# A change to a kernel

A Trainium2 kernel in Tile for eight cores. Each change is traced through the code before it is run; then its result is given, and at the end why.

## The inputs

From the reference program:

~~~python
D_MODEL = 2048
BATCH = 1
SEQ = 512
DEPTH = 1
HEAD_DIM = D_MODEL // 16
N_HEADS_MOBA = 6
N_HEADS_FOX = 6
N_HEADS_MEM = 4
W_MOBA = N_HEADS_MOBA * HEAD_DIM
W_FOX = N_HEADS_FOX * HEAD_DIM
W_MEM = N_HEADS_MEM * HEAD_DIM
MIX_WIDTH = W_MOBA + W_FOX + W_MEM
IN_WIDTH = 4 * W_MOBA + 4 * W_FOX + N_HEADS_FOX + 2 * W_MEM
N_MEM = 256
MOBA_BLOCK = 256
MOBA_TOPK = 3
MOBA_Q_CHUNK = 16
FOX_Q_BLOCK = 128
T5_BUCKETS = 32
T5_MAX_DIST = 128
EPS = 1e-6
NEG = -1e30
kernel_name = "hybrid_moba_fox_memory_parallel_heads"
_drawn_inputs = setup_float32
def setup_float32(seed: int = 0) -> dict:
    key = jax.random.key(0)
    ks = jax.random.split(key, 11)
    f32 = jnp.float32
    x = jax.random.normal(ks[0], (BATCH, SEQ, D_MODEL), f32)
    mem = jax.random.normal(ks[1], (BATCH, N_MEM, D_MODEL), f32)
    w_in = jax.random.normal(ks[2], (DEPTH, D_MODEL, IN_WIDTH), f32) * D_MODEL ** -0.5
    b_forget = 2.0 + 0.5 * jax.random.normal(ks[3], (DEPTH, N_HEADS_FOX), f32)
    w_mem_kv = jax.random.normal(ks[4], (DEPTH, D_MODEL, 2 * W_MEM), f32) * D_MODEL ** -0.5
    w_out = jax.random.normal(ks[5], (DEPTH, MIX_WIDTH, D_MODEL), f32) * MIX_WIDTH ** -0.5
    g_pre = 1.0 + 0.1 * jax.random.normal(ks[6], (DEPTH, D_MODEL), f32)
    g_post = 1.0 + 0.1 * jax.random.normal(ks[7], (DEPTH, D_MODEL), f32)
    g_mem = 1.0 + 0.1 * jax.random.normal(ks[8], (DEPTH, D_MODEL), f32)
    rel_bias = 0.5 * jax.random.normal(ks[9], (N_HEADS_MOBA, T5_BUCKETS), f32)
    return {"x": x, "mem": mem, "w_in": w_in, "b_forget": b_forget, "w_mem_kv": w_mem_kv,
            "w_out": w_out, "g_pre": g_pre, "g_post": g_post, "g_mem": g_mem,
            "rel_bias": rel_bias}
def setup_float32(seed=0):
    import zlib
    import numpy as np
    out = dict(_drawn_inputs(seed))
    spreads = {}
    factors = {'g_mem': 2.897}
    for name, (base, spread) in spreads.items():
        noise = np.random.default_rng([zlib.crc32(name.encode()), seed]).standard_normal(out[name].shape)
        drawn = base * np.exp(spread * noise) if base else spread * noise
        out[name] = jnp.asarray(drawn.astype(out[name].dtype))
    for name, factor in factors.items():
        out[name] = (out[name] * factor).astype(out[name].dtype)
    return out
def setup_inputs():
    return {k: jnp.asarray(v).astype(jnp.bfloat16) for k, v in setup_float32(0).items()}
~~~

## The kernel

This version passes the check below. Lines that stand in the diff are not repeated here, as marked.

~~~python
import math
import numpy as np
import concourse.bass as bass
from concourse import mybir
from concourse.libnrt import PhysicalAddress, get_dma_mask_from_physical, logical_to_physical_core_id
BF16 = mybir.dt.bfloat16
F32 = mybir.dt.float32
ACT = mybir.ActivationFunctionType
ALU = mybir.AluOpType
S, D, DH = 512, 2048, 128
KT = D // 128
NT = S // 128
EPS = 1e-6
BIG = 1e30
SCALE = DH ** -0.5
NKEY = (256, 256, 384, 512)
GROUPS = [list(range(8))]
def input_shard_spec():
    return {}
def _bucket(d):
    n = max(d, 0)
    if n < 16:
        return n
    nf = np.float32(n)
    large = 16 + int(np.float32(np.log(nf / np.float32(16)) / np.float32(math.log(8.0))) * np.float32(16))
    return min(large, 31)
def _constants():
    import ml_dtypes
    bf = ml_dtypes.bfloat16
    ident = np.eye(128, dtype=np.float32)
    tri = np.tril(np.ones((128, 128)))
    maskd = np.where(tri > 0, 0.0, BIG)
    mask = np.zeros((128, 2, 256), np.float32)
    mask[:, 0, :128] = maskd
    mask[:, 0, 128:] = BIG
    mask[:, 1, 128:] = maskd
    selp = np.zeros((128, 2, 32), np.float32)
    for p in range(128):
        selp[p, 0, p % 16] = 1.0
        selp[p, 1, 16 + p % 16] = 1.0
    grp = (np.arange(128)[:, None] % 16 == np.arange(128)[None, :] % 16).astype(np.float32) / D
    ncum = np.zeros((128, 256), np.float32)
    ncum[:, :128] = -np.triu(np.ones((128, 128)))
    ncum[:, 128:] = -1.0
    strip = np.zeros((33, 768), np.float32)
    for m in range(768):
        d = 511 - m
        if d < 0:
# ... lines 49 to 67 stand in the diff
        tc.sbuf_pool(name="const", bufs=1) as const,
        tc.sbuf_pool(name="big", bufs=1) as big,
# ... lines 70 to 81 stand in the diff
        strip_c = const.tile([33, 768], BF16, name="strip_c")
        strip_s = const.tile([6, 768], BF16, name="strip_s")
# ... lines 84 to 97 stand in the diff
        xh = [[big.tile([128, 2, 1024], BF16, name=f"xh{h}{a}") for a in range(2)] for h in range(2)]
        wqa = big.tile([128, 8, 256], BF16, name="wqa")
        wqb = big.tile([128, 8, 256], BF16, name="wqb")
        wk = big.tile([128, KT, 256], BF16, name="wk")
        wv = big.tile([128, KT, 264], BF16, name="wv")
        wg = big.tile([128, KT, 256], BF16, name="wg")
        wo = big.tile([128, 2, D], BF16, name="wo")
        mn = big.tile([128, 2, D], BF16, name="mn")
        mT = big.tile([128, KT, 256], BF16, name="mT")
        hT = [big.tile([128, KT, 256], BF16, name=f"hT{h}") for h in range(2)]
        qT = [big.tile([128, 2, 256], BF16, name=f"qT{h}") for h in range(2)]
        kT = [big.tile([128, 2, 256], BF16, name=f"kT{h}") for h in range(2)]
        vt = [big.tile([128, 256], BF16, name=f"v{t}") for t in range(NT)]
        gate = [big.tile([128, 2, 256], F32, name=f"gate{h}") for h in range(2)]
        yT = [big.tile([128, 2, 128], BF16, name=f"yT{t}") for t in range(NT)]
        nbias = [big.tile([128, 2, NKEY[t]], F32, name=f"nbias{t}") for t in range(NT)]
        recv = [big.tile([128, D], BF16, name=f"recv{t}") for t in range(NT)]
        fin01 = big.tile([128, 8, 2, 256], BF16, name="fin01")
        fin2 = big.tile([128, 8, 256], BF16, name="fin2")
        fin3 = big.tile([128, 8, 256], BF16, name="fin3")
        bias_r = big.tile([128, 2, 640], BF16, name="bias_r")
        carry = big.tile([128, 2], F32, name="carry")
        rstd = [None] * 2
        bc = [big.tile([128, 256], F32, name=f"bc{h}") for h in range(2)]
        bcq = [big.tile([128, 256], F32, name=f"bcq{h}") for h in range(2)]
        def ld(dst, src, **kw):
            nc.sync.dma_start(out=dst, in_=src, **kw)
        def load_x(h, a, parts=1):
            w = 1024 // parts
            for i in range(parts):
                c = a * 1024 + i * w
                ld(xh[h][a][:, :, i * w:(i + 1) * w], x[0, h * 256:(h + 1) * 256, c:c + w].rearrange("(t p) d -> p t d", p=128))
        def cols(src, col, n, k0=0, k1=KT):
            return src[0, k0 * 128:k1 * 128, bass.ds(col, n)].rearrange("(k p) c -> p k c", p=128)
        load_x(0, 0, 2)
        nc.scalar.dma_start(out=ident, in_=id_d[:, :])
        nc.scalar.dma_start(out=grow[0:16, :], in_=g_pre[0, :].rearrange("(k p) -> k p", p=128))
        nc.scalar.dma_start(out=grow[16:32, :], in_=g_mem[0, :].rearrange("(k p) -> k p", p=128))
        nc.scalar.dma_start(out=strip_c[:], in_=strip_d[:, :])
        nc.vector.memset(relw[:], 1.0)
# ... lines 138 to 144 stand in the diff
        nc.gpsimd.memset(vt[3][:], 0.0)
        pid = nc.partition_id()
        i3 = pid % 3
        m2 = pid % 2
        is_mem = (9 - pid) >> 3
        is_fox = (pid + 3) >> 3
        def within(v, hi):
            return nc.s_assert_within(v, 0, hi, skip_runtime_bounds_check_because="sum of role offsets over the eight core indices")
# ... lines 153 to 178 stand in the diff
                for i in range(4):
                    k = a * 8 + kk + i
                    if kk:
                        nc.scalar.activation(out=dstT[:, k, :], in_=pt[:, i, :], func=ACT.Copy, scale=gT[:, g0 + k:g0 + k + 1])
                    else:
                        nc.vector.tensor_scalar(out=dstT[:, k, :], in0=pt[:, i, :], scalar1=gT[:, g0 + k:g0 + k + 1], scalar2=None, op0=ALU.mult)
        def mean_square_part(part, ms, a):
            junk = work.tile([128, 1024], BF16, name="junk", tag="junk", bufs=1)
# ... lines 187 to 213 stand in the diff
        def proj_scaled(w, src, bc, dst):
# ... lines 215 to 239 stand in the diff
                    nc.tensor.matmul(s[:, 256:n], lhsT=q, rhs=kT[1][:, h, :n - 256], start=True, stop=True, skip_group_check=True)
                sb = soft.tile([128, 512], F32, name="sb", tag="sb", bufs=2)
                nm = stat.tile([128, 1], F32, name="nm", tag="nm")
                nc.vector.tensor_tensor_reduce(out=sb[:, :n], in0=s[:, :n], in1=nbias[t][:, h, :], scale=1.0, scalar=3.0e38, op0=ALU.add, op1=ALU.min, accum_out=nm[:])
                p = soft.tile([128, 512], BF16, name="p", tag="p", bufs=3)
                sm = stat.tile([128, 1], F32, name="sm", tag="sm")
                nc.scalar.activation(out=p[:, :n], in_=sb[:, :n], func=ACT.Exp, bias=nm[:], scale=-1.0, accum_out=sm[:])
                ps.append((p, sm))
            return ps
        def normalise(t, ps):
            n = NKEY[t]
            res = []
            for p, sm in ps:
                rs = stat.tile([128, 1], F32, name="rs", tag="rs")
                nc.vector.reciprocal(rs[:], sm[:])
                pn = soft.tile([128, 512], BF16, name="pn", tag="pn")
                nc.vector.tensor_scalar(out=pn[:, :n], in0=p[:, :n], scalar1=rs[:], scalar2=None, op0=ALU.mult)
                res.append(pn)
            return res
        def p_transpose(t, pns):
# ... lines 260 to 266 stand in the diff
                    nc.scalar.copy(pT[:, h, :jn, :], pt[:, :jn, :])
                else:
                    nc.vector.tensor_copy(pT[:, h, :jn, :], pt[:, :jn, :])
# ... lines 270 to 276 stand in the diff
            nc.vector.scalar_tensor_tensor(out=yT[t][:], in0=o[:], scalar=0.5, in1=gate[t // 2][:, :, (t % 2) * 128:(t % 2 + 1) * 128], op0=ALU.mult, op1=ALU.mult)
# ... lines 278 to 284 stand in the diff
                    nc.scalar.copy(osb[:, c * 512:(c + 1) * 512], ps[:])
                else:
                    nc.vector.tensor_copy(osb[:, c * 512:(c + 1) * 512], ps[:])
# ... lines 288 to 294 stand in the diff
            junk = work.tile([128, 256], BF16, name="junk2", tag="junk2", bufs=1)
            ss = stat.tile([128, 1], F32, name="ss2", tag="ss2")
            nc.scalar.activation(out=junk[:], in_=po[:], func=ACT.Square, accum_out=ss[:])
# ... lines 298 to 304 stand in the diff
                nc.gpsimd.tensor_tensor(out=r2[:], in0=r2[:], in1=nhalf[:, 0:1], op=ALU.pow)
                nc.vector.scalar_tensor_tensor(out=dst, in0=og[:], scalar=r2[:], in1=xres[:, t, :], op0=ALU.mult, op1=ALU.add)
            return finish
        def gather_store(fin, sem, tiles, engines):
            flat = fin[:] if len(tiles) == 1 else fin[:].rearrange("p r a n -> p r (a n)")
            for arm in tc.SwitchCoreId([mybir.EngineType.Pool] + [e.engine for e in engines], n=512):
                rank = arm.logical % 8
                base = arm.logical - rank
                def mask_to_zero(r):
                    here = logical_to_physical_core_id(base + r, arm.node_id_4, trn_type="TRN2")
                    there = logical_to_physical_core_id(base, arm.node_id_4, trn_type="TRN2")
                    return get_dma_mask_from_physical(here, there), PhysicalAddress.from_phys(there, node_id=arm.node_id_4)
                if rank:
                    dma_mask, pa = mask_to_zero(rank)
                    cc.remote_dma(flat[:, rank, :], flat[:, 0, :], remote_sem=sem, pid=pa.pnc, routing_id=pa.rid, dma_engine_mask=dma_mask)
                else:
                    total = sum(bin(mask_to_zero(r)[0]).count("1") for r in range(1, 8))
                    cc.wait_inc(sem, total, acquire=[flat])
                    i = 0
                    for a, t in enumerate(tiles):
                        src = fin[:] if len(tiles) == 1 else fin[:, :, a, :]
                        dst = out[0, t * 128:(t + 1) * 128, :].rearrange("(r h) (c n) -> c h r n", r=8, c=8)
                        for c in range(8):
                            engines[i % len(engines)].dma_start(out=dst[c], in_=src[16 * c:16 * c + 16, :, :])
# ... lines 329 to 337 stand in the diff
                nc.scalar.copy(nbias[2][:, h, :], pb[:, 128:512])
                nc.vector.tensor_copy(nbias[3][:, h, :], pb[:])
        def bias_mem():
            for t in range(NT):
                nc.gpsimd.memset(nbias[t][:, :, 0:256], 0.0)
                if NKEY[t] > 256:
                    nc.gpsimd.memset(nbias[t][:, :, 256:], BIG)
        def fox_nlf(fz):
            az = stat.tile([128, 2, 2], F32, name="az", tag="az")
            nc.vector.tensor_scalar(out=az[:], in0=fz[:], scalar1=-1.0, scalar2=None, op0=ALU.mult)
            nc.vector.tensor_tensor(out=az[:], in0=az[:], in1=fz[:], op=ALU.max)
            nc.scalar.activation(out=az[:], in_=az[:], func=ACT.Exp, scale=-1.0)
            nc.scalar.activation(out=az[:], in_=az[:], func=ACT.Ln, bias=1.0)
            nlf = stat.tile([128, 2, 2], F32, name="nlf", tag="nlf")
# ... lines 352 to 365 stand in the diff
                nc.vector.tensor_copy(carry[:], psc[:, :, 255])
                for a in range(2):
                    for h in range(2):
                        nc.vector.tensor_tensor(out=nbias[a][:, h, :], in0=psc[:, h, :], in1=mask[:, a, :], op=ALU.add)
            else:
                for h in range(2):
                    nc.vector.scalar_tensor_tensor(out=nbias[2][:, h, 256:384], in0=psc[:, h, 0:128], scalar=carry[:, h:h + 1], in1=mask[:, 0, 0:128], op0=ALU.add, op1=ALU.add)
# ... lines 373 to 380 stand in the diff
        def scale_q(hf, pq):
# ... lines 382 to 388 stand in the diff
                strips()
            mean_square_part(xh[0][a], ms, a)
            for k in range(8 * a, 8 * a + 8):
# ... lines 392 to 500 stand in the diff
            gather_store(fin01, cc.sems[4], [0, 1], [nc.sync])
            values(3, pT3)
            out_proj(3)
            reduce_rows(2, fins[2])()
            gather_store(fin2, cc.sems[5], [2], [nc.sync])
            reduce_rows(3, fins[3])()
            gather_store(fin3, cc.sems[6], [3], [nc.sync, nc.scalar])
~~~

## The check

Each version is built for the chip and then run in the instruction-level simulator with its race detector on. The run must end, and the outputs must be finite and agree with the reference within bounds. A version can fail by a data race, a semaphore race, a deadlock, NaN or inf, wrong values, a read of memory that it has not written, or a refusal by the build. The simulator fills memory that was never written with NaN and refuses most reads of bytes that still belong to an earlier tile. Tile gives a tile its slot at its first write; tiles of one tag take their slots in the order in which the code first writes them, while other ready work may be reordered; a deadlock over slots is found when the kernel is built. The race detector takes semaphore waits and drains, with what follows from them, as order. Queue order serves between TensorE's matmuls and transposes, except in the row-tile case below; on another engine it does not order a compute instruction's write after an earlier compute instruction's read, whatever the distance. It also counts as data races, when nothing orders them, two engines on one PSUM bank and 32-partition quadrant, reads included; two matmuls from different row tiles of one tiling mode into one bank and quadrant; and two Pool instructions in which different Q7 cores both read or both write the same 16 partitions, the cores being counted from each operand's start partition. A wait on an engine's compute instruction covers its earlier compute instructions. Most reads of SBUF or PSUM bytes last written under another tensor's name are refused, padding included.

## Change 1, to the kernel above

~~~diff
--- before.py
+++ after.py
@@ -49,19 +49,20 @@
             strip[32, m] = BIG
         else:
             strip[_bucket(d), m] = -1.0
-    cb = np.concatenate([ident[::-1], mask.reshape(128, 512), selp.reshape(128, 64)], axis=1).astype(bf)
-    cf = np.concatenate([ident, grp, ncum], axis=1).astype(np.float32)
-    return ident.astype(bf), cb, cf, strip.astype(bf)
+    fox = np.concatenate([mask.reshape(128, 512), ncum], axis=1).astype(bf)
+    return ident.astype(bf), ident[::-1].astype(bf), fox, selp.reshape(128, 64).astype(bf), grp, strip.astype(bf)
 def kernel(tc, ins, outs):
     import contextlib
     nc = tc.nc
     out = outs[0]
     x, mem, w_in, w_kv, w_out = ins["x"], ins["mem"], ins["w_in"], ins["w_mem_kv"], ins["w_out"]
     g_pre, g_post, g_mem, rel_bias, b_forget = ins["g_pre"], ins["g_post"], ins["g_mem"], ins["rel_bias"], ins["b_forget"]
-    id_np, cb_np, cf_np, strip_np = _constants()
+    id_np, flip_np, fox_np, sel_np, grp_np, strip_np = _constants()
     id_d = nc.inline_tensor(id_np, name="id_const")
-    cb_d = nc.inline_tensor(cb_np, name="cb_const")
-    cf_d = nc.inline_tensor(cf_np, name="cf_const")
+    flip_d = nc.inline_tensor(flip_np, name="flip_const")
+    fox_d = nc.inline_tensor(fox_np, name="fox_const")
+    sel_d = nc.inline_tensor(sel_np, name="sel_const")
+    grp_d = nc.inline_tensor(grp_np, name="grp_const")
     strip_d = nc.inline_tensor(strip_np, name="strip_const")
     strip_scratch = nc.dram_tensor("strip_scratch", [6, 768], BF16)
     with (
@@ -70,12 +71,15 @@
         tc.sbuf_pool(name="work", bufs=2) as work,
         tc.sbuf_pool(name="soft", bufs=4) as soft,
         tc.sbuf_pool(name="stat", bufs=4) as stat,
-        tc.psum_pool(name="psA", bufs=3) as psA,
-        tc.psum_pool(name="psS", bufs=2) as psS,
-        tc.psum_pool(name="psT", bufs=2) as psT,
-        tc.psum_pool(name="psM", bufs=1) as psM,
+        tc.psum_pool(name="ps", bufs=1) as psum,
         tc.manual_schedule(),
     ):
+        turn = {"a": 0, "s": 0, "t": 0, "m": 0}
+        banks = {"a": 3, "s": 2, "t": 2, "m": 1}
+        def bank(kind, shape, dtype, name):
+            i = turn[kind] % banks[kind]
+            turn[kind] += 1
+            return psum.tile(shape, dtype, name=name, tag=f"{kind}{i}")
         ident_t = const.tile([128, 128], BF16, name="ident")
         ident = ident_t[:]
         relw = const.tile([33, 6], BF16, name="relw")
@@ -84,14 +88,17 @@
         grow = const.tile([32, 128], BF16, name="grow")
         gT = const.tile([128, 32], F32, name="gT")
         warm = const.tile([128, 512], BF16, name="warm")
-        ones_f = const.tile([128, 128], F32, name="ones_f")
+        ones_b = const.tile([128, 128], BF16, name="ones_b")
         nhalf = const.tile([128, 2], F32, name="nhalf")
-        cf = const.tile([128, 512], F32, name="cf")
-        identf, grpf, ncum = cf[:, 0:128], cf[:, 128:256], cf[:, 256:512]
-        cb = const.tile([128, 128 + 512 + 64], BF16, name="cb")
-        flip = cb[:, 0:128]
-        mask = cb[:, 128:640].rearrange("p (a n) -> p a n", a=2)
-        selp = cb[:, 640:704].rearrange("p (a n) -> p a n", a=2)
+        flip_t = const.tile([128, 128], BF16, name="flip")
+        flip = flip_t[:]
+        fox_t = const.tile([128, 768], BF16, name="fox_c")
+        mask = fox_t[:, 0:512].rearrange("p (a n) -> p a n", a=2)
+        ncum = fox_t[:, 512:768]
+        sel_t = const.tile([128, 64], BF16, name="selp")
+        selp = sel_t[:].rearrange("p (a n) -> p a n", a=2)
+        grp_t = const.tile([128, 128], F32, name="grp")
+        grpf = grp_t[:]
         bfg = const.tile([128, 2], BF16, name="bfg")
         gpost = const.tile([128, 256], BF16, name="gpost")
         xres = const.tile([128, NT, 256], BF16, name="xres")
@@ -138,7 +145,7 @@
         nc.scalar.dma_start(out=relw[0:32, :], in_=rel_bias[:, :].rearrange("o b -> b o"), allow_slow_non_contiguous=True)
         nc.vector.memset(warm[:], 0.0)
         nc.vector.memset(nhalf[:], -0.5)
-        nc.vector.memset(ones_f[:], 1.0)
+        nc.vector.memset(ones_b[:], 1.0)
         nc.scalar.activation(out=gT[:, 0:1], in_=nhalf[:, 0:1], func=ACT.Exp)
         nc.gpsimd.memset(kT[1][:], 0.0)
         nc.gpsimd.memset(vt[2][:], 0.0)
@@ -153,26 +160,24 @@
         qcol = within(i3 * 256 + is_mem * 6150 + is_fox * 3072, 6406)
         gcol = within(i3 * 256 + 2304 + is_mem * 4358 + is_fox * 3072, 6918)
         orow = within(i3 * 256 + is_mem * 1536 + is_fox * 768, 1792)
-        nc.gpsimd.dma_start(out=cf[:], in_=cf_d[:, :])
-        nc.gpsimd.dma_start(out=cb[:], in_=cb_d[:, :])
         nc.gpsimd.dma_start(out=bfg[:], in_=b_forget[0:1, bass.ds(i3 * 2, 2)].broadcast_to([128, 2]), allow_slow_non_contiguous=True)
         ld(wqa[:], cols(w_in, qcol, 256, 0, 8))
         load_x(0, 1)
         ld(wqb[:], cols(w_in, qcol, 256, 8, 16))
-        pw = psM.tile([128, 512], F32, name="pw", tag="m")
+        pw = bank("m", [128, 512], F32, "pw")
         for i in range(7):
             nc.tensor.matmul(pw[:], lhsT=warm[:, 0:128], rhs=warm[:], start=True, stop=True)
-        pg0 = psM.tile([128, 32], BF16, name="pg0", tag="m")
+        pg0 = bank("m", [128, 32], BF16, "pg0")
         nc.tensor.transpose(pg0[:], grow[:], ident[0:32, 0:32])
         nc.vector.tensor_copy(gT[:], pg0[:])
         def strips():
             for c in range(2):
-                pstrip = psS.tile([6, 512], F32, name="pstrip", tag="s")
+                pstrip = bank("s", [6, 512], F32, "pstrip")
                 nc.tensor.matmul(pstrip[:, :384], lhsT=relw[:], rhs=strip_c[:, c * 384:(c + 1) * 384], start=True, stop=True)
                 nc.vector.tensor_copy(strip_s[:, c * 384:(c + 1) * 384], pstrip[:, :384])
         def transpose_part(src, dstT, g0, a):
             for kk in range(0, 8, 4):
-                pt = psT.tile([128, 4, 256], BF16, name="pt", tag="pt")
+                pt = bank("t", [128, 4, 256], BF16, "pt")
                 for i in range(4):
                     for t in range(2):
                         nc.tensor.transpose(pt[:, i, t * 128:(t + 1) * 128], src[:, t, (kk + i) * 128:(kk + i + 1) * 128], ident)
@@ -187,27 +192,38 @@
             nc.scalar.activation(out=junk[:], in_=part[:, 0, :], func=ACT.Square, scale=D ** -0.5, accum_out=ms[:, a, 0:1])
             junk = work.tile([128, 1024], BF16, name="junkv", tag="junkv", bufs=1)
             nc.vector.tensor_tensor_reduce(out=junk[:], in0=part[:, 1, :], in1=part[:, 1, :], scale=1.0 / D, scalar=0.0, op0=ALU.mult, op1=ALU.add, accum_out=ms[:, a, 1:2])
-        def make_rstd(ms, name):
-            rstd = big.tile([128, 2], F32, name=f"rstd_{name}")
+        def make_rstd(ms, name, rstd=None):
+            if rstd is None:
+                rstd = big.tile([128, 2], F32, name=f"rstd_{name}")
             nc.gpsimd.tensor_tensor(out=rstd[:], in0=ms[:, 0, :], in1=ms[:, 1, :], op=ALU.add)
             nc.gpsimd.tensor_scalar(out=rstd[:], in0=rstd[:], scalar1=EPS, scalar2=None, op0=ALU.add)
             nc.gpsimd.tensor_tensor(out=rstd[:], in0=rstd[:], in1=nhalf[:], op=ALU.pow)
             return rstd
-        def make_bc(rstd, bc):
-            dg = work.tile([128, 256], F32, name="dg", tag="dg", bufs=1)
-            for t in range(2):
-                nc.vector.tensor_scalar(out=dg[:, t * 128:(t + 1) * 128], in0=identf, scalar1=rstd[:, t:t + 1], scalar2=None, op0=ALU.mult)
-            ps = psM.tile([128, 256], F32, name="psbc", tag="m")
-            nc.tensor.matmul(ps[:], lhsT=ones_f[:], rhs=dg[:], start=True, stop=True)
+        def split2(src, shape, name):
+            hi = stat.tile(shape, BF16, name=f"{name}_hi", tag=f"{name}_hi")
+            nc.vector.tensor_copy(hi[:], src)
+            lo = stat.tile(shape, F32, name=f"{name}_lo", tag=f"{name}_lo")
+            nc.vector.tensor_tensor(out=lo[:], in0=src, in1=hi[:], op=ALU.subtract)
+            hf = stat.tile(shape, F32, name=f"{name}_hf", tag=f"{name}_hf")
+            nc.vector.tensor_copy(hf[:], hi[:])
+            return hf, lo
+        def diag(rstd):
+            dg = work.tile([128, 2, 256], BF16, name="dg", tag="dg")
+            for i, part in enumerate(split2(rstd[:], [128, 2], "rs2")):
+                for t in range(2):
+                    nc.vector.tensor_scalar(out=dg[:, i, t * 128:(t + 1) * 128], in0=ident, scalar1=part[:, t:t + 1], scalar2=None, op0=ALU.mult)
+            return dg
+        def make_bc(dg, bc):
+            ps = bank("m", [128, 256], F32, "psbc")
+            for i in range(2):
+                nc.tensor.matmul(ps[:], lhsT=ones_b[:], rhs=dg[:, i, :], start=i == 0, stop=i == 1)
             nc.vector.tensor_copy(bc[:], ps[:])
-        def both(ap):
-            return ap[:].rearrange("p (o n) -> p o n", o=1).broadcast_to([128, 2, 256])
         def wslice(w, k, h):
             if w is None:
                 w, k = (wqa, k) if k < 8 else (wqb, k - 8)
             return w[:, k, h * 128:(h + 1) * 128]
         def proj_head(w, src, h):
-            ps = psA.tile([128, 256], F32, name="pproj", tag="psA")
+            ps = bank("a", [128, 256], F32, "pproj")
             for k in range(KT):
                 nc.tensor.matmul(ps[:], lhsT=wslice(w, k, h), rhs=src[:, k, :], start=k == 0, stop=k == KT - 1)
             return ps
@@ -215,25 +231,29 @@
             for h in range(2):
                 ps = proj_head(w, src, h)
                 nc.vector.tensor_tensor(out=dst[:, h, :], in0=ps[:], in1=bc[:], op=ALU.mult)
-        def proj_v(src, t, rstd, dst, forget=None):
+        def proj_v(src, rstd, dst, forget=None):
             n = 256 if forget is None else 258
-            ps = psA.tile([128, 512], F32, name="pvv", tag="psA")
-            for k in range(KT):
-                nc.tensor.matmul(ps[:, :n], lhsT=src[:, k, t * 128:(t + 1) * 128], rhs=wv[:, k, 0:n], start=k == 0, stop=k == KT - 1)
-            if forget is not None:
-                nc.vector.scalar_tensor_tensor(out=forget[:, :, t], in0=ps[:, 256:258], scalar=rstd[:, t:t + 1], in1=bfg[:], op0=ALU.mult, op1=ALU.add)
-            nc.scalar.activation(out=dst[:], in_=ps[:, :256], func=ACT.Copy, scale=rstd[:, t:t + 1])
+            ps = [bank("a", [128, 512], F32, "pvv"), bank("s", [128, 512], F32, "pvv")]
+            for a in range(2):
+                for t in range(2):
+                    for k in range(8 * a, 8 * a + 8):
+                        nc.tensor.matmul(ps[t][:, :n], lhsT=src[:, k, t * 128:(t + 1) * 128], rhs=wv[:, k, 0:n], start=k == 0, stop=k == KT - 1)
+            for t in range(2):
+                if forget is not None:
+                    nc.vector.scalar_tensor_tensor(out=forget[:, :, t], in0=ps[t][:, 256:258], scalar=rstd[:, t:t + 1], in1=bfg[:], op0=ALU.mult, op1=ALU.add)
+                nc.scalar.activation(out=dst[t][:], in_=ps[t][:, :256], func=ACT.Copy, scale=rstd[:, t:t + 1])
         def gate_evac(hf, h, ps):
             z = work.tile([128, 256], F32, name="z", tag="z")
             nc.vector.tensor_tensor(out=z[:], in0=ps[:], in1=bc[hf][:], op=ALU.mult)
             th = work.tile([128, 256], F32, name="th", tag="th")
             nc.scalar.activation(out=th[:], in_=z[:], func=ACT.Tanh, scale=0.5)
-            nc.vector.scalar_tensor_tensor(out=gate[hf][:, h, :], in0=th[:], scalar=1.0, in1=z[:], op0=ALU.add, op1=ALU.mult)
+            nc.gpsimd.tensor_scalar(out=th[:], in0=th[:], scalar1=1.0, scalar2=None, op0=ALU.add)
+            nc.gpsimd.tensor_tensor(out=gate[hf][:, h, :], in0=th[:], in1=z[:], op=ALU.mult)
         def scores(t):
             n, hf = NKEY[t], t // 2
             ps = []
             for h in range(2):
-                s = psS.tile([128, 512], F32, name="s", tag="s")
+                s = bank("s", [128, 512], F32, "s")
                 q = qT[hf][:, h, (t % 2) * 128:(t % 2 + 1) * 128]
                 nc.tensor.matmul(s[:, :256], lhsT=q, rhs=kT[0][:, h, :], start=True, stop=True)
                 if n > 256:
@@ -260,7 +280,7 @@
             jn = NKEY[t] // 128
             pT = work.tile([128, 2, 4, 128], BF16, name="pT", tag="pT")
             for h in range(2):
-                pt = psT.tile([128, 4, 128], BF16, name="ptp", tag="pt")
+                pt = bank("t", [128, 4, 128], BF16, "ptp")
                 for j in range(jn):
                     nc.tensor.transpose(pt[:, j, :], pns[h][:, j * 128:(j + 1) * 128], ident)
                 if h:
@@ -270,7 +290,7 @@
             return pT
         def values(t, pT):
             jn = NKEY[t] // 128
-            o = psA.tile([128, 2, 128], F32, name="pv", tag="psA")
+            o = bank("a", [128, 2, 128], F32, "pv")
             for h in range(2):
                 for j in range(jn):
                     nc.tensor.matmul(o[:, h, :], lhsT=vt[j][:, h * 128:(h + 1) * 128], rhs=pT[:, h, j, :], start=j == 0, stop=j == jn - 1, skip_group_check=True)
@@ -278,7 +298,7 @@
         def out_proj(t):
             osb = work.tile([128, D], BF16, name="osb", tag="osb")
             for c in range(4):
-                ps = psA.tile([128, 512], F32, name="po", tag="psA")
+                ps = bank("a", [128, 512], F32, "po")
                 for h in range(2):
                     nc.tensor.matmul(ps[:], lhsT=yT[t][:, h, :], rhs=wo[:, h, c * 512:(c + 1) * 512], start=h == 0, stop=h == 1)
                 if c % 2:
@@ -288,7 +308,7 @@
             inc = cc.remote_dma_broadcast_einops(recv[t][:], osb[:], remote_sem=cc.sems[t], rearrange="R (S h) n -> S (R h) n")
             cc.wait_inc(cc.sems[t], inc, acquire=[recv[t][:]])
         def reduce_rows(t, dst):
-            po = psS.tile([128, 256], F32, name="por", tag="s")
+            po = bank("s", [128, 256], F32, "por")
             for o in range(2):
                 for c in range(4):
                     nc.tensor.matmul(po[32 * c:32 * c + 32, :], lhsT=selp[:, o, :], rhs=recv[t][:, (2 * c + o) * 256:(2 * c + o + 1) * 256], start=o == 0, stop=o == 1, skip_group_check=True)
@@ -298,7 +318,7 @@
             og = work.tile([128, 256], F32, name="og", tag="og")
             nc.vector.tensor_tensor(out=og[:], in0=po[:], in1=gpost[:], op=ALU.mult)
             def finish():
-                pg = psM.tile([128, 1], F32, name="pg", tag="m")
+                pg = bank("m", [128, 1], F32, "pg")
                 nc.tensor.matmul(pg[:], lhsT=grpf, rhs=ss[:], start=True, stop=True)
                 r2 = stat.tile([128, 1], F32, name="r2", tag="r2")
                 nc.vector.tensor_scalar(out=r2[:], in0=pg[:], scalar1=EPS, scalar2=None, op0=ALU.add)
@@ -329,9 +349,9 @@
                             i += 1
         def bias_moba():
             for h in range(2):
-                pb = psS.tile([128, 512], F32, name="pb", tag="s")
+                pb = bank("s", [128, 512], F32, "pb")
                 nc.tensor.matmul(pb[:], lhsT=flip, rhs=bias_r[:, h, 0:512], start=True, stop=True)
-                pb0 = psM.tile([128, 256], F32, name="pb0", tag="m")
+                pb0 = bank("m", [128, 256], F32, "pb0")
                 nc.tensor.matmul(pb0[:], lhsT=flip, rhs=bias_r[:, h, 384:640], start=True, stop=True)
                 nc.scalar.copy(nbias[0][:, h, :], pb0[:])
                 nc.scalar.copy(nbias[1][:, h, :], pb[:, 256:512])
@@ -352,14 +372,19 @@
             nc.vector.tensor_scalar(out=nlf[:], in0=fz[:], scalar1=0.0, scalar2=None, op0=ALU.min)
             nc.vector.tensor_tensor(out=nlf[:], in0=az[:], in1=nlf[:], op=ALU.subtract)
             return nlf
-        def fox_bias(hf, nlf):
-            psc = psM.tile([128, 2, 256], F32, name="psc", tag="m")
-            for h in range(2):
-                lhs = [work.tile([128, 128], F32, name="lhs", tag=f"lhs{i}") for i in range(2)]
+        def fox_lhs(nlf):
+            lhs = work.tile([128, 2, 4, 128], BF16, name="lhs", tag="lhs", bufs=1)
+            for i, part in enumerate(split2(nlf[:], [128, 2, 2], "nl2")):
+                for h in range(2):
+                    for t in range(2):
+                        nc.vector.tensor_scalar(out=lhs[:, h, 2 * i + t, :], in0=ones_b[:], scalar1=part[:, h, t:t + 1], scalar2=None, op0=ALU.mult)
+            return lhs
+        def fox_bias(hf, lhs):
+            psc = bank("m", [128, 2, 256], F32, "psc")
+            for h in range(2):
                 for i in range(2):
-                    nc.vector.tensor_scalar(out=lhs[i][:], in0=ones_f[:], scalar1=nlf[:, h, i:i + 1], scalar2=None, op0=ALU.mult)
-                nc.tensor.matmul(psc[:, h, :], lhsT=lhs[0][:], rhs=ncum[:, 0:256], start=True, stop=False, skip_group_check=True)
-                nc.tensor.matmul(psc[:, h, 128:256], lhsT=lhs[1][:], rhs=ncum[:, 0:128], start=False, stop=True, skip_group_check=True)
+                    nc.tensor.matmul(psc[:, h, :], lhsT=lhs[:, h, 2 * i, :], rhs=ncum, start=i == 0, stop=False, skip_group_check=True)
+                    nc.tensor.matmul(psc[:, h, 128:256], lhsT=lhs[:, h, 2 * i + 1, :], rhs=ncum[:, 0:128], start=False, stop=i == 1, skip_group_check=True)
             if hf == 0:
                 nc.scalar.copy(nbias[2][:, :, 0:256], psc[:])
                 nc.scalar.copy(nbias[3][:, :, 0:256], psc[:])
@@ -373,8 +398,8 @@
                     nc.vector.scalar_tensor_tensor(out=nbias[3][:, h, 256:512], in0=psc[:, h, :], scalar=carry[:, h:h + 1], in1=mask[:, 1, :], op0=ALU.add, op1=ALU.add)
         def norm_half(hf, ms):
             rstd[hf] = make_rstd(ms, f"x{hf}")
-        def norm_rows(hf):
-            make_bc(rstd[hf], bc[hf])
+        def norm_rows(hf, dg):
+            make_bc(dg, bc[hf])
             nc.vector.tensor_scalar(out=bcq[hf][:], in0=bc[hf][:], scalar1=-SCALE, scalar2=None, op0=ALU.mult)
         def mean_squares():
             return stat.tile([128, 2, 2], F32, name="msx", tag="msx")
@@ -382,7 +407,7 @@
             for h in range(2):
                 nc.vector.tensor_tensor(out=qT[hf][:, h, :], in0=pq[h][:], in1=bcq[hf][:], op=ALU.mult)
         ms = mean_squares()
-        pq = [psA.tile([128, 256], F32, name="pproj", tag="psA") for _ in range(2)]
+        pq = [bank("a", [128, 256], F32, "pproj") for _ in range(2)]
         for a in range(2):
             transpose_part(xh[0][a], hT[0], 0, a)
             if a == 0:
@@ -392,109 +417,126 @@
                 for h in range(2):
                     nc.tensor.matmul(pq[h][:], lhsT=wslice(None, k, h), rhs=hT[0][:, k, :], start=k == 0, stop=k == KT - 1)
         norm_half(0, ms)
+        qraw = [work.tile([128, 256], F32, name=f"qraw{h}", tag=f"qraw{h}", bufs=1) for h in range(2)]
+        for h in range(2):
+            nc.scalar.copy(qraw[h][:], pq[h][:])
+        pq = qraw
+        dg0 = diag(rstd[0])
+        rstd[1] = big.tile([128, 2], F32, name="rstd_x1")
+        def load_halves(w, src, col):
+            for a in range(2):
+                ld(w[:, 8 * a:8 * a + 8, 0:256], cols(src, col, 256, 8 * a, 8 * a + 8))
+        def keys_and_rows(srcT, bck):
+            ms = mean_squares()
+            for h in range(2):
+                ps = proj_head(wk, srcT, h)
+                nc.vector.tensor_tensor(out=kT[0][:, h, :], in0=ps[:], in1=bck[:], op=ALU.mult)
+                transpose_part(xh[1][h], hT[1], 0, h)
+                mean_square_part(xh[1][h], ms, h)
+            make_rstd(ms, None, rstd[1])
         with tc.If(pid < 2) as c1:
             for t in range(2):
                 ld(mn[:, t, :], mem[0, t * 128:(t + 1) * 128, :])
-            ld(wv[:, :, 0:256], cols(w_kv, m2 * 256 + 512, 256))
-            ld(wk[:], cols(w_kv, m2 * 256, 256))
+            load_halves(wv, w_kv, m2 * 256 + 512)
+            load_halves(wk, w_kv, m2 * 256)
+            load_x(1, 0)
+            load_x(1, 1, 2)
             ms_m = mean_squares()
-            norm_rows(0)
+            norm_rows(0, dg0)
             scale_q(0, pq)
             for a in range(2):
                 transpose_part(mn[:, :, a * 1024:(a + 1) * 1024], mT, 16, a)
                 mean_square_part(mn[:, :, a * 1024:(a + 1) * 1024], ms_m, a)
-            rstd_m = make_rstd(ms_m, "m")
+            rstd_m = big.tile([128, 2], F32, name="rstd_m")
+            make_rstd(ms_m, None, rstd_m)
+            dgm = diag(rstd_m)
             bias_mem()
-            for t in range(2):
-                proj_v(mT, t, rstd_m, vt[t])
+            proj_v(mT, rstd_m, vt[0:2])
             bc_m = big.tile([128, 256], F32, name="bc_m")
-            make_bc(rstd_m, bc_m)
-            proj_scaled(wk, mT, bc_m, kT[0])
+            make_bc(dgm, bc_m)
+            keys_and_rows(mT, bc_m)
         with c1.Else():
             with tc.If(pid < 5) as c2:
                 ld(strip_scratch[:, :], strip_s[:])
-                ld(wv[:, :, 0:256], cols(w_in, i3 * 256 + 1536, 256))
+                load_halves(wv, w_in, i3 * 256 + 1536)
                 sap = strip_scratch[bass.ds(i3 * 2, 2), :]
                 ld(bias_r[:], bass.AP(tensor=sap.tensor, offset=sap.offset, ap=[[1, 128], [768, 2], [1, 640]]))
-                ld(wk[:], cols(w_in, i3 * 256 + 768, 256))
-                proj_v(hT[0], 0, rstd[0], vt[0])
-                norm_rows(0)
+                load_halves(wk, w_in, i3 * 256 + 768)
+                ld(flip, flip_d[:, :])
+                load_x(1, 0)
+                load_x(1, 1)
+                proj_v(hT[0], rstd[0], vt[0:2])
+                norm_rows(0, dg0)
                 scale_q(0, pq)
-                proj_v(hT[0], 1, rstd[0], vt[1])
+                keys_and_rows(hT[0], bc[0])
                 bias_moba()
-                proj_scaled(wk, hT[0], bc[0], kT[0])
             with c2.Else():
-                ld(wv[:, :, 0:256], cols(w_in, i3 * 256 + 4608, 256))
                 for a in range(2):
                     ld(wv[:, 8 * a:8 * a + 8, 256:258], cols(w_in, i3 * 2 + 6144, 2, 8 * a, 8 * a + 8), allow_slow_non_contiguous=True)
-                ld(wk[:], cols(w_in, i3 * 256 + 3840, 256))
+                load_halves(wv, w_in, i3 * 256 + 4608)
+                ld(fox_t[:], fox_d[:, :])
+                load_halves(wk, w_in, i3 * 256 + 3840)
+                load_x(1, 0)
+                load_x(1, 1)
                 fz = stat.tile([128, 2, 2], F32, name="fz", tag="fz")
-                proj_v(hT[0], 0, rstd[0], vt[0], fz)
-                norm_rows(0)
+                proj_v(hT[0], rstd[0], vt[0:2], fz)
+                norm_rows(0, dg0)
                 scale_q(0, pq)
-                proj_v(hT[0], 1, rstd[0], vt[1], fz)
-                nlf = fox_nlf(fz)
-                proj_scaled(wk, hT[0], bc[0], kT[0])
-                fox_bias(0, nlf)
+                lhs = fox_lhs(fox_nlf(fz))
+                keys_and_rows(hT[0], bc[0])
+                fox_bias(0, lhs)
         ld(wg[:], cols(w_in, gcol, 256))
-        load_x(1, 0)
-        load_x(1, 1)
         ld(wo[:], w_out[0, bass.ds(orow, 256), :].rearrange("(h p) d -> p h d", p=128))
+        ld(sel_t[:], sel_d[:, :])
+        ld(grpf, grp_d[:, :])
         xr_src = x[0, :, :].rearrange("(t r) (c n) -> c r t n", t=NT, c=8)
         for c in range(8):
             ld(gpost[16 * c:16 * c + 16, :], g_post[0:1, c * 256:(c + 1) * 256].broadcast_to([16, 256]))
             ld(xres[16 * c:16 * c + 16, :, :], xr_src[c, bass.ds(pid * 16, 16), :, :])
         fins = [fin01[:, 0, 0, :], fin01[:, 0, 1, :], fin2[:, 0, :], fin3[:, 0, :]]
         with tc.collective(replica_groups=GROUPS, shared_outs=[r[:] for r in recv] + [fin01[:], fin2[:], fin3[:]], sems=7) as cc:
+            dg1 = diag(rstd[1])
             g = proj_head(wg, hT[0], 0)
             p0 = scores(0)
             gate_evac(0, 0, g)
+            norm_rows(1, dg1)
             g = proj_head(wg, hT[0], 1)
             p0 = normalise(0, p0)
             p1 = scores(1)
             gate_evac(0, 1, g)
+            pq = [proj_head(None, hT[1], 0)]
             p1 = normalise(1, p1)
-            ms = mean_squares()
-            for a in range(2):
-                transpose_part(xh[1][a], hT[1], 0, a)
             pT0 = p_transpose(0, p0)
             pT1 = p_transpose(1, p1)
-            for a in range(2):
-                mean_square_part(xh[1][a], ms, a)
-            norm_half(1, ms)
-            pq = [proj_head(None, hT[1], 0)]
+            pq.append(proj_head(None, hT[1], 1))
             values(0, pT0)
             values(1, pT1)
-            norm_rows(1)
-            pq.append(proj_head(None, hT[1], 1))
             scale_q(1, pq)
+            g = proj_head(wg, hT[1], 0)
+            gate_evac(1, 0, g)
             out_proj(0)
             out_proj(1)
             with tc.If(pid >= 2) as c1:
                 with tc.If(pid < 5) as c2:
-                    for t in range(2):
-                        proj_v(hT[1], t, rstd[1], vt[2 + t])
+                    proj_v(hT[1], rstd[1], vt[2:4])
                     proj_scaled(wk, hT[1], bc[1], kT[1])
                 with c2.Else():
                     fz = stat.tile([128, 2, 2], F32, name="fz", tag="fz")
-                    for t in range(2):
-                        proj_v(hT[1], t, rstd[1], vt[2 + t], fz)
-                    nlf = fox_nlf(fz)
+                    proj_v(hT[1], rstd[1], vt[2:4], fz)
+                    lhs = fox_lhs(fox_nlf(fz))
                     proj_scaled(wk, hT[1], bc[1], kT[1])
-                    fox_bias(1, nlf)
-            g = proj_head(wg, hT[1], 0)
+                    fox_bias(1, lhs)
+            g = proj_head(wg, hT[1], 1)
             p2 = scores(2)
-            gate_evac(1, 0, g)
-            g = proj_head(wg, hT[1], 1)
-            p2 = normalise(2, p2)
             p3 = scores(3)
             gate_evac(1, 1, g)
             f0 = reduce_rows(0, fins[0])
+            p2 = normalise(2, p2)
+            f1 = reduce_rows(1, fins[1])
             pT2 = p_transpose(2, p2)
             p3 = normalise(3, p3)
-            f1 = reduce_rows(1, fins[1])
+            f0()
             values(2, pT2)
-            f0()
             pT3 = p_transpose(3, p3)
             out_proj(2)
             f1()
~~~

### Trace

1. Hunks in order, without judgement.
- Constants: `cb`/`cf` split into `flip`, `fox` (bf16 mask plus ncum), `sel`, `grp`, each with its own tile and DMA.
- PSUM: four pools become one with `bufs=1`. `bank(kind, …)` picks tag `a0..a2`, `s0..s1`, `t0..t1` or `m0` from a Python counter.
- `ones_f` becomes bf16 `ones_b`; the two GpSimd constant loads go.
- `make_rstd` takes a target; `split2`, `diag` and a two-pass `make_bc` are new.
- `proj_v` does both row tiles, one in an `a` bank and one in an `s` bank.
- `gate_evac` ends on GpSimd.
- `fox_lhs` is new; `fox_bias` does four matmuls per head.
- `qraw` copies `pq`; the second half of x is loaded, transposed and squared inside the role arms.
- The tail is reordered: both `pq` projections precede `values(0)`, and `scores(3)` precedes `normalise(2)`.

2. PSUM space. The tags are 3+2+2+1 = 8, each one slot. The largest tiles are `[128, 512]` F32 and `[128, 4, 256]` BF16, both 2048 bytes. Eight 2 KiB banks hold them exactly.

3. SBUF space. Constants fall from 3968 to 2688 bytes. `dg` goes from 1024 to 2×1024, `qraw` adds 2048, and the small `stat` tags add under 1 KiB. Growth is about 2.5 KiB; the printed big tiles come to roughly 160 KiB against about 208 KiB usable. It closes.

4. New constants: who writes before the read? `flip` is loaded in the arm that calls `bias_moba`. `fox_t` is loaded in the fox arm, and only fox cores call `fox_bias`, in both If blocks. `sel_t` and `grpf` are loaded on every core before `reduce_rows`. `ones_b` is memset at the start. `rstd[1]`, `hT[1]` and `xh[1]` are written in all three arms, by `load_x(1, …)` and `keys_and_rows`. No unwritten read appears.

5. Numbers. `split2` forms hi in bf16 and lo = src − hi in F32. `diag` multiplies each by the bf16 identity into bf16, so two passes keep about 16 bits. `start=i == 0, stop=i == 1` sums them in one bank. -1, 0 and 1 are exact in bf16, and `BIG` only masks. This is accurate enough.

6. `fox_bias` accumulation bits. For h=0, the first matmul has start=True over columns 0..255. The 128:256 matmul then adds, and so do both i=1 matmuls. For h=1, start=True clears the whole bank's bits, as the Trainium skill's PSUM page says, but h=0 is already complete and its data stays. The indices `2 * i` and `2 * i + 1` match `lhs[:, h, 2 * i + t, :]`. The sum is right.

7. `proj_v` has two groups open at once, interleaved by `a` and `t`. They are in different banks (`a*` and `s*`), so neither start clears the other's bits. `dst[t]` gets `vt[0:2]` or `vt[2:4]`. It closes.

8. GpSimd in `gate_evac`: `th`, `z` and `gate` are all SBUF and start at partition 0, so each core reads its own partitions. PSUM is read only by the VectorE line for `z`. Legal.

9. Does the fixed rotation ever give a tile a bank whose holder is read only later? The `a` counter is traced by hand; every arm's Python body is traced, so each arm advances it. `pq` takes a0, a1 (turns 0, 1). Each arm takes one for `proj_v` and two for `keys_and_rows`: turns 2–4, 5–7, 8–10. Then `g` takes a2 (11), the second `g` a0 (12), `pq[0]` a1 (13), `pq[1]` a2 (14), `values(0)` a0 (15), `values(1)` a1 (16).

10. Turn 16 falls on the tag that `pq[0]` holds. The only reader of `pq[0]` is `scale_q(1, pq)`, printed after `values(1, pT1)`. So the TensorE matmuls of `values(1)` wait for the release of `pq[0]`, which waits for VectorE's `out=qT[hf][:, h, :], in0=pq[h][:]`.

11. What stands before that on VectorE? `values(1)` ends with the VectorE write `out=yT[t][:], in0=o[:]`, which needs those same matmuls. If VectorE keeps code order, the cycle is: matmuls of `values(1)`, slot a1, `scale_q`, the `yT[1]` write, matmuls of `values(1)`. No data dependency requires `scale_q` to follow `yT[1]`, so a scheduler free to reorder could lift it. The kernel is under `tc.manual_schedule()`, whose name indicates that the written order is kept; its body is not printed.

12. Did the old code have this cycle? Its order was `pq[0]`, `values(0)`, `values(1)`, `pq[1]` over three shared `psA` slots. `values(1)` could take the third slot and `pq[1]` the slot `values(0)` had given up. With one slot per tag that freedom is gone, so the cycle is new.

13. The other `a` turns. `g` takes a2 (17), after `scale_q`. `out_proj` takes turns 18–25, each evacuated at once. The tail arms take 26–31 and the last `g` a2 (32), with no `a` tile before its `gate_evac`. No further conflict.

14. The `s`, `t` and `m` tiles are consumed within the helper that makes them, as with `scores`, `pb`, `por`, `pt`, `psbc`, `psc`, `pg`. They close.

15. Tag `p` has three buffers, and `scores(2)` then `scores(3)` want four before `normalise(2)`. The fourth Exp on ScalarE waits for VectorE's `normalise(2)`. The VectorE work ahead of that (the `sb` reductions, `z`, `og`) needs only TensorE results, so in-order queues still drain. It is no queue cycle, though a strictly sequential slot allocator would stop here too.

16. Weighing. Data, numbers, space and legality close. The one cycle is on tag `a1`, between `pq[0]` and `values(1)`. It is certain if the written VectorE order holds, and absent if `scale_q` may be lifted. With a manual schedule the forecast is a deadlock over slots found at build, held with moderate confidence.

Verdict before the run: it deadlocks (chance of passing: 42 in 100).

### Result

The version deadlocked.

~~~text
concourse.bass_interp.DeadlockException: Deadlock detected!
Tile pv_1127 (needed by I-1128, InstMatmult from kernel.py::296) is waiting for a slot of tag 'a1' of pool 'ps' (bufs=1); all of that tag's slots are held by pproj_1061.
If the tiles on a line above must be live at the same time, raise bufs= for their tag or give some of them another tag.
Core 0, ins I-1129, InstMatmult from kernel.py::296 deadlocked waiting for instruction I-1128, InstMatmult from kernel.py::296 to start in instruction I-1129
Core 0, ins I-1130, InstMatmult from kernel.py::296 deadlocked waiting for instruction I-1129, InstMatmult from kernel.py::296 to start in instruction I-1130
Core 0, ins I-1132, InstTensorScalarPtr from kernel.py::297 deadlocked waiting for instruction I-1129, InstMatmult from kernel.py::296 to complete in instruction I-1132
Core 0, ins I-1132, InstTensorScalarPtr from kernel.py::297 deadlocked waiting for instruction I-1131, InstMatmult from kernel.py::296 to complete in instruction I-1132
Core 0, ins I-1133, InstTensorTensor from kernel.py::408 deadlocked waiting for instruction I-1132, InstTensorScalarPtr from kernel.py::297 to start in instruction I-1133
Core 0, ins I-1134, InstTensorTensor from kernel.py::408 deadlocked waiting for instruction I-1133, InstTensorTensor from kernel.py::408 to start in instruction I-1134
Core 0, ins I-1136, InstMatmult from kernel.py::228 deadlocked waiting for instruction I-1131, InstMatmult from kernel.py::296 to start in instruction I-1136
Core 0, ins I-1137, InstMatmult from kernel.py::228 deadlocked waiting for instruct
~~~

## Trying a fix

Steps 10 and 11 found it: `pv_1127`, first written by I-1128, wants `a1`, held by `pproj_1061`; the releasing read, I-1133 at line 408, stands behind I-1132, the `yT` write at line 297. The repair tried here reads `pq[0]` before `values(1, pT1)`.

~~~diff
--- before.py
+++ after.py
@@ -510,7 +510,7 @@
             pT1 = p_transpose(1, p1)
             pq.append(proj_head(None, hT[1], 1))
+            scale_q(1, pq)
             values(0, pT0)
             values(1, pT1)
-            scale_q(1, pq)
             g = proj_head(wg, hT[1], 0)
             gate_evac(1, 0, g)
~~~

`scale_q` needs only both finished projections and `bcq[1]`, which `norm_rows(1, dg1)` wrote, so `a1` is freed without either `yT` write. No turn or byte count changes. The remaining risk lies behind the old stop: the fourth Exp waits for a `p` slot until `normalise(2)`, but the printed VectorE work before that needs no later ScalarE result. Races stay untested. Chance of passing: 76 in 100.

The patched version deadlocked.

~~~text
concourse.bass_interp.DeadlockException: Deadlock detected!
Tile p_1431 (needed by I-1433, InstActivation from kernel.py::266) is waiting for a slot of tag 'p' (without tag= or offset=, a tile's tag is its name) of pool 'soft' (bufs=3); all of that tag's slots are held by p_1404, p_1413, p_1422.
If the tiles on a line above must be live at the same time, raise bufs= for their tag or give some of them another tag.
Core 0, ins I-1437, InstActivation from kernel.py::249 deadlocked waiting for instruction I-1433, InstActivation from kernel.py::266 to start in instruction I-1437
Core 0, ins I-1438, InstTensorScalarPtr from kernel.py::250 deadlocked waiting for instruction I-1437, InstActivation from kernel.py::249 to complete in instruction I-1438
[cut]
~~~

### A second try, on top of the first

The run shows that the `a1` fault is gone and that a second one, noted in step 15 and cleared wrongly there, was behind it. `p_1404`, `p_1413` and `p_1422` fill the three buffers of `p`. The fourth Exp of `scores(2)` and `scores(3)`, I-1433, needs a slot that only `normalise(2, p2)` frees. The change printed that call after `scores(3)` and `reduce_rows(0, fins[0])`. The Tanh I-1437 waits behind I-1433, and I-1438, the add on GpSimd, behind the Tanh; the message is cut there. Likely the rest is this: the Square of `reduce_rows(0)` stands behind the Exp, the VectorE product `og` reads the same bank of `po` and is ordered after Square, and `normalise(2)` follows `og`. One repair is to free a slot before the fourth Exp. Normalising before `scores(3)` does so without more SBUF.

~~~diff
--- before.py
+++ after.py
@@ -529,8 +529,8 @@
             g = proj_head(wg, hT[1], 1)
             p2 = scores(2)
+            p2 = normalise(2, p2)
             p3 = scores(3)
             gate_evac(1, 1, g)
             f0 = reduce_rows(0, fins[0])
-            p2 = normalise(2, p2)
             f1 = reduce_rows(1, fins[1])
             pT2 = p_transpose(2, p2)
~~~

`normalise(2)` now waits only for the two Exps of `scores(2)`, and both `p` buffers are free in written order before `scores(3)` wants its second. TensorE order, PSUM turns and byte totals stay as they were, and `pn` has four buffers for the four results. Tags `s0` and `s1` are still released by the `sb` reductions. What is left is a later fault that this stop hid, such as a race. Chance of passing: 83 in 100.

The patched version passed the check.

The patched version passed, though it was not run on a chip: both slot waits are gone. The first try's "the printed VectorE work before that needs no later ScalarE result" is false: `og` waits for `Square`. The first edit cures its fault; the second cures the other but gives up issuing the `scores(3)` reductions and Exps before `normalise(2)`. A fourth `p` buffer, 1 KiB more, is another place to mend.

## Why change 1 failed

The deciding rule, borne out by the first message: a tile waits for a slot of its own tag, and VectorE instructions here start in written order. The earlier kernel also read `pq` after `values(1, pT1)`, but its three `psA` slots were interchangeable, so no tile was bound to the slot of an unread one.

The second fault needs one rule more. ScalarE and VectorE may not be on one PSUM bank at once, so Tile orders `og` after the `Square` written before it. ScalarE keeps written order too, and a blocked Exp therefore holds back the VectorE work behind `og`. The second message shows the full `p` slots and the Tanh held behind the Exp, but is cut before it could name `Square`, `og` or `normalise(2)`, so those links are read from the code; the passing run agrees with them. The earlier kernel called `normalise(2, p2)` before `scores(3)`, which kept three `p` buffers enough.

On a chip. The build stops while the instructions are being ordered, so no program exists and nothing reaches a chip.

The trace in hindsight. The forecast was right, by the right cause. Steps 9 to 11 decided it; turns 13 and 16, tag a1 and the VectorE order all recount. Step 11 guessed at the unprinted effect of `tc.manual_schedule()`; the first message settles it for VectorE.

Step 3's "roughly 160 KiB" is high: the printed big tiles, `bc_m` included and the 8-byte `carry` and `rstd` tiles left out, add to 154368 bytes, about 151 KiB. Step 14's "consumed within the helper that makes them" misses `pw` and `pg0`, made outside any helper; `pw` is never read.

Step 15 is false where it says that `og` needs only TensorE results and that there is no queue cycle. It counted the `p` slots rightly but overlooked that `og` shares a bank with `Square`. Step 16's "The one cycle is on tag `a1`" is false for the same reason. The build stopped at 'a1' first; once that wait was gone, the next run stopped on tag `p`. The patched version keeps three buffers and normalises before `scores(3)`, as the kernel did before the change.

To carry over. When a pool of interchangeable PSUM slots becomes one-slot tags chosen by a counter, number every allocation and check that the tag's previous tile has its last read written before the new tile's readers on the same engine, and that this read does not wait for the new tile through another engine either. When a call that frees buffers moves later, count the live tiles of its tag and follow the queue order of each engine, shared PSUM banks included.
